# A change to a kernel

A Trainium2 kernel in Tile. Each change is traced through the code before it is run; then its result is given, and at the end why.

## The inputs

From the reference program:

~~~python
D_MODEL = 1024
BATCH = 1
SEQ = 2048
DEPTH = 1
PLE_DIM = 256
MIX_WIDTH = D_MODEL
GDN_WIDTH = MIX_WIDTH // 2
HGRN_WIDTH = MIX_WIDTH - GDN_WIDTH
HEAD_DIM = 128
GDN_HEADS = GDN_WIDTH // HEAD_DIM
HGRN_HEADS = HGRN_WIDTH // HEAD_DIM
CONV_WIDTH = 4
GDN_CHUNK = 64
HGRN_CHUNK = 16
D_FF = 4 * D_MODEL
EPS = 1e-6
OFF_GDN_QKV = 0
OFF_GDN_Z = OFF_GDN_QKV + 3 * GDN_WIDTH
OFF_GDN_A = OFF_GDN_Z + GDN_WIDTH
OFF_GDN_B = OFF_GDN_A + GDN_HEADS
OFF_HG_F = OFF_GDN_B + GDN_HEADS
OFF_HG_I = OFF_HG_F + HGRN_WIDTH
OFF_HG_Q = OFF_HG_I + HGRN_WIDTH
OFF_HG_G = OFF_HG_Q + HGRN_WIDTH
IN_COLS = OFF_HG_G + HGRN_WIDTH
kernel_name = 'hymba_gdn_hgrn2_sandwich_ple'
_drawn_inputs = setup_inputs
def setup_inputs(seed: int = 0) -> dict:
    key = jax.random.key(seed)
    ks = jax.random.split(key, 20)
    f32 = jnp.float32
    nrm = lambda k, shape, scale: scale * jax.random.normal(k, shape, f32)
    gain = lambda k, shape: 1.0 + 0.02 * jax.random.normal(k, shape, f32)
    return {
        'x': jax.random.normal(ks[0], (BATCH, SEQ, D_MODEL), f32),
        'p': jax.random.normal(ks[1], (DEPTH, BATCH, SEQ, PLE_DIM), f32),
        'pre_mix_norm': gain(ks[2], (DEPTH, D_MODEL)),
        'w_in': nrm(ks[3], (DEPTH, D_MODEL, IN_COLS), D_MODEL ** -0.5),
        'gdn_conv': nrm(ks[4], (DEPTH, CONV_WIDTH, 3 * GDN_WIDTH), CONV_WIDTH ** -0.5),
        'gdn_a_log': jnp.log(jax.random.uniform(ks[5], (DEPTH, GDN_HEADS), f32, 1.0, 16.0)),
        'gdn_dt_bias': nrm(ks[6], (DEPTH, GDN_HEADS), 0.1),
        'gdn_norm': gain(ks[7], (DEPTH, HEAD_DIM)),
        'hgrn_lb_logits': nrm(ks[8], (DEPTH, HGRN_WIDTH), 1.0),
        'hgrn_norm': gain(ks[9], (DEPTH, HEAD_DIM)),
        'w_out': nrm(ks[10], (DEPTH, MIX_WIDTH, D_MODEL), MIX_WIDTH ** -0.5),
        'post_mix_norm': gain(ks[11], (DEPTH, D_MODEL)),
        'pre_mlp_norm': gain(ks[12], (DEPTH, D_MODEL)),
        'w_mlp_up': nrm(ks[13], (DEPTH, D_MODEL, D_FF), D_MODEL ** -0.5),
        'w_mlp_down': nrm(ks[14], (DEPTH, D_FF, D_MODEL), D_FF ** -0.5),
        'post_mlp_norm': gain(ks[15], (DEPTH, D_MODEL)),
        'w_ple_proj': nrm(ks[16], (DEPTH, PLE_DIM, D_MODEL), PLE_DIM ** -0.5),
        'ple_norm': gain(ks[17], (DEPTH, D_MODEL)),
        'w_ple_gate': nrm(ks[18], (DEPTH, D_MODEL, D_MODEL), D_MODEL ** -0.5),
    }
def setup_inputs(seed=0):
    import zlib
    import numpy as np
    out = dict(_drawn_inputs(seed))
    spreads = {}
    factors = {'gdn_a_log': 4.188,
     'gdn_dt_bias': 8.0,
     'gdn_norm': 21.2,
     'hgrn_norm': 15.867,
     'post_mix_norm': 10.544,
     'pre_mlp_norm': 14.339,
     'post_mlp_norm': 18.501,
     'ple_norm': 36.394}
    for name, (base, spread) in spreads.items():
        noise = np.random.default_rng([zlib.crc32(name.encode()), seed]).standard_normal(out[name].shape)
        drawn = base * np.exp(spread * noise) if base else spread * noise
        out[name] = __import__('jax').numpy.asarray(drawn.astype(out[name].dtype))
    for name, factor in factors.items():
        out[name] = (out[name] * factor).astype(out[name].dtype)
    return out
~~~

## The kernel

This version passes the check below. Parts that the changes do not touch are left out, as marked.

~~~python
from contextlib import ExitStack
from functools import partial
import numpy as np
import concourse.bass as bass
import concourse.tile as tile
from concourse import mybir
from concourse._compat import with_exitstack
F32 = mybir.dt.float32
F32R = mybir.dt.float32r
BF16 = mybir.dt.bfloat16
U32 = mybir.dt.uint32
AF = mybir.ActivationFunctionType
ALU = mybir.AluOpType
AX = mybir.AxisListType
PSUM = bass.MemoryType.PSUM
DRAM = bass.MemoryType.DRAM
P = 128
T = 2048
D = 1024
KD = D // P
QT = 512
NQ = T // QT
NC = QT // P
FF = 4096
PLE = 256
EPS = 1e-6
LEVELS = (1, 2, 4, 8, 16, 32, 64)
SB = 32
NB = P // SB
GR = P // (NC * NB)
GC = SB // GR
R_PREMIX, R_POSTMIX, R_PREMLP, R_POSTMLP, R_PLE = 0, 8, 16, 24, 32
R_GNORM, R_HNORM, R_LB, R_CONV = 40, 41, 42, 46
N_ROWS = R_CONV + 48
C_IDENT, C_NEG, C_UNIT, C_MASK = 0, 1, 2, 3
N_CONST = C_MASK + 2 * len(LEVELS)
OUT_STEPS = (1, 5) + tuple(range(7, 15)) + (15, 25)
MLP_STEPS = (1, 5) + tuple(range(7, 25, 2))
A_STEPS = ((4, 6, 7, 9, 10, 12, 14, 16, 17, 18, 19, 20, 21, 22, 24, 26, 28, 30, 32, 34, 36)
           + tuple(range(38, 50)) + (50, 52, 54, 55, 57, 59))
I_STEPS = (22,)
B_STEPS = (24, 26, 28, 30, 32, 34, 36, 38, 40, 42, 43, 44, 45, 46, 48, 50, 51, 53, 55)
A_LAST = A_STEPS[:14] + (24, 25, 27, 28, 29, 30, 31) + tuple(range(32, 44)) + (44, 46, 48, 49, 51, 53)
B_LAST = (24, 25, 26, 27, 28, 29, 30, 31, 32, 33, 34, 35, 36, 37, 39, 41, 42, 44, 46)
LAST = 44
def constants():
    j = np.arange(P)[:, None]
    i = np.arange(P)[None, :]
    c = np.zeros((P, N_CONST, P), np.float32)
    c[:, C_IDENT] = (i == j)
    c[:, C_NEG] = np.where(j <= i, 0.0, -1e30)
    c[:, C_UNIT] = (i % SB == GC * (j % GR) + i // SB)
    for n, s in enumerate(LEVELS):
        i = np.concatenate([m * P + np.arange(P).reshape(-1, 2, s)[:, 1].reshape(-1) for m in range(NC)])[None, :]
        m = (j // (2 * s) == i % P // (2 * s)) & (j % (2 * s) < s)
        c[:, C_MASK + 2 * n : C_MASK + 2 * n + 2] = m.reshape(P, 2, P)
    return c
@with_exitstack
def trunk(ctx, tc, x, xT, pT, vecs, w_in, w_ab, gdn_a_log, gdn_dt_bias, w_out, w_up, w_down,
          w_ple, w_gate, consts, out):
    nc = tc.nc
    V, S, G, PE = nc.vector, nc.scalar, nc.gpsimd, nc.tensor
    cp = ctx.enter_context(tc.tile_pool(name="cp", bufs=1))
    ra = ctx.enter_context(tc.tile_pool(name="ra", bufs=10))
    wctx = ctx.enter_context(ExitStack())
    wp = wctx.enter_context(tc.tile_pool(name="wp", bufs=3, side="right"))
    st = ctx.enter_context(tc.tile_pool(name="st", bufs=2))
    sm = ctx.enter_context(tc.tile_pool(name="sm", bufs=3))
    dr = ctx.enter_context(tc.tile_pool(name="dr", bufs=1, space=DRAM))
    pm = ctx.enter_context(tc.tile_pool(name="pm", bufs=2, space=PSUM))
    pp = ctx.enter_context(tc.tile_pool(name="pp", bufs=4, space=PSUM))
    ph = pp
    po = ctx.enter_context(tc.tile_pool(name="po", bufs=2, space=PSUM))
    def bank(name, pool=None):
        return (pool or pm).tile([P, QT], F32, tag="ps", name=name)
    def blk(c):
        return slice(c * P, (c + 1) * P)
    mixers = ctx.enter_context(ExitStack())
    cm = mixers.enter_context(tc.tile_pool(name="cm", bufs=1))
    cst = cm.tile([P, N_CONST, P], F32, name="cst")
    rows = cp.tile([N_ROWS, P], F32, name="rows")
    dec = cp.tile([4, 2], F32, name="dec")
# ... lines 83 to 86 left out
    def over_chunks(m):
        return m[:, None, :].broadcast_to([P, NC, P])
    cols = cp.tile([P, N_ROWS], F32, name="cols")
    gate_w = cp.tile([P, 2], F32, name="gate_w")
    ple_w = cp.tile([P, KD], F32, name="ple_w")
    def col(r):
        return cols[:, r : r + 1]
    lg = cols[:, R_LB : R_LB + 4]
    lb = cp.tile([P, 4], F32, name="lb")
    lb1 = cp.tile([P, 4], F32, name="lb1")
    ha = cp.tile([P, 4], F32, name="ha")
    hna = cp.tile([P, 4], F32, name="hna")
    hb = cp.tile([P, 4], F32, name="hb")
    nexpa = cp.tile([4, 1], F32, name="nexpa")
    def vectors():
        ps = bank("ps_rows", pp)
# ... lines 103 to 116 left out
    mhalf = cp.tile([P, NC], F32, name="mhalf")
    V.memset(mhalf, -0.5)
    one = cm.tile([P, P], F32, name="one")
    ones = cp.tile([P, P], F32R, name="ones")
    V.memset(one, 1.0)
    V.tensor_copy(ones, one)
    def rsqrt(v):
        G.tensor_tensor(v, v, mhalf, ALU.pow)
    def split(t, eng, raw):
        S.activation(t[:, 0], raw, AF.Copy)
        eng.tensor_tensor(t[:, 1], raw, t[:, 0], ALU.subtract)
    def weights(name, src, k=KD):
        w = wp.tile([P, 2, k, P], F32R, tag="whl", name=f"w_{name}")
        raw = wp.tile([P, k, P], F32, tag="raw", name=f"raw_{name}", bufs=2)
        nc.sync.dma_start(raw, src)
        split(w, G, raw)
        return w
    cached, sumd = {}, {}
    def keep(key, w):
        c = dr.tile([P, 2 * KD * P], F32, name=f"cache_{key}")
        nc.sync.dma_start(c, w.bitcast(F32).rearrange("p h k n -> p (h k n)"))
        cached[key] = c
    def reload(key, name):
        w = wp.tile([P, 2, KD, P], F32R, tag="whl", name=f"w_{name}")
        nc.sync.dma_start(w.bitcast(F32).rearrange("p h k n -> p (h k n)"), cached[key])
        return w
    def gemm(ps, terms):
        n = len(terms)
        for i, (a, b) in enumerate(terms):
            PE.matmul(ps, a, b, start=i == 0, stop=i == n - 1)
    def project(ps, w, xt):
        terms = []
        for k, xk in enumerate(xt):
            terms += [(w[:, 0, k, :], xk[:, 0, :]), (w[:, 0, k, :], xk[:, 1, :]), (w[:, 1, k, :], xk[:, 0, :])]
        gemm(ps, terms)
    def operand(pool, src, name, scale=None, rsb=None, raw=None, stage=None):
        if raw is None:
            raw = stage.tile([P, QT], F32, tag="ld", name=f"raw_{name}", bufs=2)
            nc.sync.dma_start(raw, src)
        if scale is not None:
            V.scalar_tensor_tensor(raw, raw, scale, rsb, ALU.mult, ALU.mult)
        t = pool.tile([P, 2, QT], F32R, tag="ring", name=name)
        split(t, V, raw)
        return t
    def plain(t):
        return t[:, 1].bitcast(F32)
    def split_in_place(t):
        S.activation(t[:, 0], plain(t), AF.Copy)
        V.tensor_tensor(t[:, 1], plain(t), t[:, 0], ALU.subtract)
    def squares(acc, src, k, name, eng=V):
        if acc is None:
            acc = st.tile([P, QT], F32, tag="acc", name=f"acc_{name}", bufs=3)
            S.activation(acc, src, AF.Square)
        else:
            sq = st.tile([P, QT], F32, tag="sq", name=f"sq_{name}_{k}", bufs=1)
            S.activation(sq, src, AF.Square)
            eng.tensor_tensor(acc, acc, sq, ALU.add)
        return acc
    def spread(m, name):
        rd = dr.tile([1, QT], F32, name=f"rd_{name}")
        nc.sync.dma_start(rd.rearrange("o (p n) -> (o p) n", n=NC), m)
        return rd
    def spread_load(rd, name, pool=None, tag="rsb", bufs=2):
        rsb = (pool or st).tile([P, QT], F32, tag=tag, name=f"rsb_{name}", bufs=bufs)
        nc.sync.dma_start(rsb, rd.broadcast_to([P, QT]))
        return rsb
    def row_norm(acc, scale, eps, name):
        out = []
        for _ in norm_steps(acc, scale, eps, name, out.append):
            pass
        return out[0]
    def tok(q):
        return slice(q * QT, (q + 1) * QT)
    mixd = [[dr.tile([P, QT], F32, name=f"mixd{q}_{k}") for k in range(KD)] for q in range(NQ)]
    h1d = [[dr.tile([P, QT], F32, name=f"h1d{q}_{k}") for k in range(KD)] for q in range(NQ)]
    h2d = [[dr.tile([P, QT], F32, name=f"h2d{q}_{k}") for k in range(KD)] for q in range(NQ)]
    ed = [[dr.tile([P, QT], F32, name=f"ed{q}_{k}") for k in range(KD)] for q in range(NQ)]
    ple_r = [None] * NQ
    def norm_steps(acc, scale, eps, name, done, pool=None):
        hl = st.tile([P, 2, QT], F32R, tag="hl", name=f"hl_{name}", bufs=1)
        split(hl, V, acc)
        yield
        ps = bank(f"nrm_{name}", pool or pp)
        PE.matmul(ps, ones, hl[:, 0, :], start=True, stop=False)
        PE.matmul(ps, ones, hl[:, 1, :], start=False, stop=True)
        row = acc[0:1, :]
        S.activation(row, ps[0:1, :], AF.Copy)
        sd = dr.tile([1, QT], F32, name=f"sd_{name}")
        nc.sync.dma_start(sd, row)
        yield
        m = sm.tile([P, NC], F32, tag="m", name=f"m_{name}")
        nc.sync.dma_start(m, sd.rearrange("o (p n) -> (o p) n", n=NC))
        V.tensor_scalar(m, m, scale, eps, ALU.mult, ALU.add)
        rsqrt(m)
        yield
        rd = dr.tile([1, QT], F32, name=f"rd_{name}")
        nc.sync.dma_start(rd.rearrange("o (p n) -> (o p) n", n=NC), m)
        done(rd)
    def stage_ple(i, name):
        raw = wp.tile([P, KD, P], F32, tag="raw", name=f"raw_{name}", bufs=2)
        nc.sync.dma_start(raw.rearrange("p (d k) n -> p d k n", k=2),
                          w_ple[4 * i : 4 * i + 4].rearrange("d p k n -> p d k n"))
        def ready(eng):
            w = wp.tile([P, 2, KD, P], F32R, tag="whl", name=f"w_{name}")
            for half in range(2):
                sl = slice(half * KD // 2, (half + 1) * KD // 2)
                split(w[:, :, sl], eng, raw[:, sl])
            return w
        return ready
    def embed_tile(q, d, w, pt, accs, pool, bufs):
        ps = bank(f"mme_{q}_{d}")
        project(ps, w[:, :, 2 * (d % 4) : 2 * (d % 4) + 2], pt)
        e = pool.tile([P, QT], F32, tag="ld", name=f"e{q}_{d}", bufs=bufs)
        S.activation(e, ps, AF.Copy)
        accs[q] = squares(accs[q], ps, d, f"e{q}")
        return lambda: nc.sync.dma_start(ed[q][d], e)
    ctx.enter_context(tc.manual_schedule(engines={mybir.EngineType.PE}))
    x_r, xts, accs = {}, {0: []}, {0: None, 1: None}
    turn, second = [0], []
    def next_pool():
        turn[0] += 1
        return ra if (turn[0] - 1) % 28 < 10 else second[0]
    xin = {}
    def mix_operands(q):
        xin[q] = []
        for k in range(KD):
            t = next_pool().tile([P, 2, QT], F32R, tag="ring", name=f"mixT{q}_{k}")
            nc.sync.dma_start(plain(t), mixd[q][k])
            split_in_place(t)
            xin[q].append(t)
            yield
    clock, agenda = [0], {}
    def tick():
        for gen in agenda.pop(clock[0], ()):
            next(gen, None)
        clock[0] += 1
    with ExitStack() as ectx:
        es = ectx.enter_context(tc.tile_pool(name="es", bufs=1))
        with tc.manual_schedule(engines={mybir.EngineType.SP}):
            ple0 = stage_ple(0, "plea0")
            praw = [es.tile([P, 2, QT], F32, name=f"praw{q}") for q in range(2)]
            nc.sync.dma_start(praw[0], pT[:, tok(0)].rearrange("(k p) t -> p k t", p=P))
            rows4 = x[tok(0), :].rearrange("(p c) d -> p c d", c=NC)
            xs = es.tile([P, NC, D], F32, name="xs")
            for c in range(0, NC, 2):
# ... lines 262 to 265 left out
            nc.sync.dma_start(dec[:, 1:2], gdn_dt_bias.rearrange("o h -> h o"))
            nc.sync.dma_start(praw[1], pT[:, tok(1)].rearrange("(k p) t -> p k t", p=P))
            ple1 = stage_ple(1, "plea1")
            xraw = es.tile([P, KD, QT], F32, name="xraw")
            for k in range(0, KD, 2):
                nc.sync.dma_start(xraw[:, k : k + 2],
                                  xT[k * P : (k + 2) * P, tok(0)].rearrange("(k p) t -> p k t", p=P))
            nc.sync.dma_start(cst[:, C_NEG:], consts[:, C_NEG:])
            ple = [ple0(V), None]
            pts = [[operand(ra, None, f"pT{q}_{k}", raw=praw[q][:, k]) for k in range(2)] for q in range(1)]
            ss = sm.tile([P, NC], F32, tag="ss", name="ss_x0")
            for c in range(NC):
# ... lines 278 to 281 left out
            for d in range(4):
                stores.append(embed_tile(0, d, ple[0], pts[0], accs, es, 6))
                if d == 1:
                    vectors()
            pts.append([operand(ra, None, f"pT1_{k}", raw=praw[1][:, k]) for k in range(2)])
            ple[1] = ple1(V)
            x_r[0] = spread(ss, "x0")
            rsb = spread_load(x_r[0], "x0")
            for d, q in [(d, 1) for d in range(4)] + [(d, q) for d in range(4, KD) for q in range(2)]:
                stores.append(embed_tile(q, d, ple[d // 4], pts[q], accs, es, 6))
                stores.pop(0)()
                if len(xts[0]) < KD:
                    k = len(xts[0])
                    xts[0].append(operand(ra, None, f"xt0_{k}", col(R_PREMIX + k), rsb, raw=xraw[:, k]))
            for f in stores:
                f()
    with mixers as mctx:
        mp = mctx.enter_context(tc.tile_pool(name="mp", bufs=1))
        m2 = mctx.enter_context(tc.tile_pool(name="m2", bufs=2))
        def flat(t):
            return t.rearrange("p a b -> p (a b)")
        def mt(name, tag, bufs=1, shape=(P, NC, P)):
            return mp.tile(list(shape), F32, tag=tag, name=name, bufs=bufs)
        hist = mp.tile([P, 12, 3], F32, name="hist")
        bound = mp.tile([P, 12, 3], F32, name="bound")
        V.memset(bound, 0.0)
        um = {lev: mp.tile([P, NC, P], F32, name=f"um{lev}") for lev in (5, 6)}
# ... lines 309 to 311 left out
        for h in range(8):
            s0 = mp.tile([P, P], F32, tag=f"S{h}", name=f"S{h}_0", bufs=2)
            V.memset(s0, 0.0)
            state[h] = s0
        def x_scale(q):
            ss2 = sm.tile([P, 2, NC], F32, tag="ss2", name=f"ss2_x{q}")
            rows4 = x[tok(q), :].rearrange("(p c) d -> p c d", c=NC)
            for c in range(NC):
                for a in range(2):
                    t = m2.tile([P, QT], F32, tag="ld", name=f"xs{q}_{c}_{a}", bufs=2)
                    nc.sync.dma_start(t, rows4[:, c, a * QT : (a + 1) * QT])
                    S.activation(t, t, AF.Square, accum_out=ss2[:, a, c : c + 1])
                    yield
            ss = sm.tile([P, NC], F32, tag="ss", name=f"ss_x{q}")
            V.tensor_tensor(ss, ss2[:, 0, :], ss2[:, 1, :], ALU.add)
            V.tensor_scalar(ss, ss, 1.0 / D, EPS, ALU.mult, ALU.add)
            rsqrt(ss)
            yield
            x_r[q] = spread(ss, f"x{q}")
        def stage(name, src, k=KD):
            raw = wp.tile([P, k, P], F32, tag="raw", name=f"raw_{name}", bufs=2)
            nc.sync.dma_start(raw, src)
            def ready():
                w = wp.tile([P, 2, k, P], F32R, tag="whl", name=f"w_{name}")
                split(w, G, raw)
                return w
            return ready
        def decays(ps, q):
            gb = mt(f"gb_{q}", "gb", 1, (36, QT))
            sp = m2.tile([4, QT], F32, tag="tmp", name=f"sp_{q}")
            se = m2.tile([4, QT], F32, tag="th", name=f"se_{q}")
            S.activation(sp, ps[0:4, :], AF.Identity, bias=dec[:, 1:2])
            V.memset(gb, 0.0)
            S.activation(gb[32:36, :], ps[32:36, :], AF.Tanh, scale=0.5)
            V.tensor_scalar(gb[32:36, :], gb[32:36, :], 0.5, 0.5, ALU.mult, ALU.add)
            V.scalar_tensor_tensor(se, sp, -1.0, sp, ALU.mult, ALU.max)
            S.activation(se, se, AF.Exp, scale=-1.0)
            S.activation(se, se, AF.Ln, bias=1.0)
            V.scalar_tensor_tensor(sp, sp, 0.0, se, ALU.max, ALU.add)
            V.tensor_scalar(sp, sp, nexpa, None, ALU.mult)
            for c in range(NC):
                V.tensor_tensor_scan(gb[0:4, blk(c)], one[0:4, :], sp[:, blk(c)], 0.0, ALU.mult, ALU.add)
            gd = dr.tile([4, QT], F32, name=f"gd{q}")
            decay[q] = [gd, None]
            yield
            nc.sync.dma_start(gd, gb[0:4, :])
            ps = bank(f"ps_gb_{q}", ph)
            for c in range(NC):
                PE.transpose(ps[:, c * 36 : (c + 1) * 36], gb[:, blk(c)], ident[:36, :36])
            gcol = sm.tile([P, NC, 36], F32, tag="gcol", name=f"gcol_{q}", bufs=2)
            V.tensor_copy(gcol.rearrange("p c n -> p (c n)"), ps[:, : NC * 36])
            decay[q][1] = gcol
        def silu2(dst, src, name):
            th = m2.tile([P, QT], F32, tag="th", name=f"th_{name}")
            S.activation(th, src, AF.Tanh, scale=0.5)
            V.scalar_tensor_tensor(dst, th, 1.0, src, ALU.add, ALU.mult)
        def boundary():
            w = cols[:, R_CONV : R_CONV + 36].rearrange("p (t j) -> p t j", t=3)
            V.tensor_tensor(bound, hist, w[:, 0, :, None].broadcast_to([P, 12, 3]), ALU.mult)
            for tap, n in ((1, 2), (2, 1)):
                t = sm.tile([P, 12, n], F32, tag="bt", name=f"bt{tap}", bufs=1)
                V.tensor_tensor(t, hist[:, :, tap:], w[:, tap, :, None].broadcast_to([P, 12, n]), ALU.mult)
                V.tensor_tensor(bound[:, :, :n], bound[:, :, :n], t, ALU.add)
        def conv_silu(ps, j, name, tag, bufs):
            acc = m2.tile([P, QT], F32, tag="tmp", name=f"acc_{name}")
            S.activation(acc, ps, AF.Copy, scale=col(R_CONV + 36 + j))
            for tap in range(3):
                w, d = col(R_CONV + tap * 12 + j), 3 - tap
                V.scalar_tensor_tensor(acc[:, d:], ps[:, : QT - d], w, acc[:, d:], ALU.mult, ALU.add)
            V.tensor_tensor(acc[:, :3], acc[:, :3], bound[:, j, :], ALU.add)
            S.activation(hist[:, j, :], ps[:, QT - 3 :], AF.Copy)
            y = m2.tile([P, QT], F32, tag=tag, name=f"y_{name}", bufs=bufs)
            silu2(y, acc, name)
            return y
        def turned(src, name, pool=None):
            ps = bank(f"t_{name}", pool)
            for c in range(NC):
                PE.transpose(ps[:, blk(c)], src[:, blk(c)], ident)
            return ps
        def gate(ps, n, name):
            th = m2.tile([P, QT], F32, tag="th", name=f"th_{name}")
            zt = m2.tile([P, QT], F32, tag="zt", name=f"zt_{name}", bufs=4)
            S.activation(th, ps, AF.Tanh, scale=0.5)
            S.activation(zt, ps, AF.Copy, scale=gate_w[:, n : n + 1])
            V.scalar_tensor_tensor(zt, th, 1.0, zt, ALU.add, ALU.mult)
            return zt
        def finish(q, h, pso, zt, extra, eps, n):
            og = st.tile([P, QT], F32, tag="late", name=f"og_{n}")
            sq = st.tile([P, QT], F32, tag="acc", name=f"osq_{n}", bufs=3)
            S.activation(sq, pso, AF.Square, scale=P ** -0.5)
            V.tensor_tensor(og, pso, zt, ALU.mult)
            if extra is not None:
                V.tensor_tensor(sq, sq, extra, ALU.add)
            rd = []
            yield from norm_steps(sq, 1.0, eps, n, rd.append)
            yield
            rsb = spread_load(rd[0], n)
            V.tensor_tensor(og, og, rsb, ALU.mult)
            yield
            nc.sync.dma_start(mixd[q][h], og)
        def gdn_mixer(q, h, live):
            n = f"g{q}_{h}"
            gd, gcol = decay[q]
            gc = gcol[:, :, h : h + 1].rearrange("p c o -> p (c o)")
            beta = gcol[:, :, 32 + h : 33 + h].rearrange("p c o -> p (c o)")
            gf = mt(f"gf_{n}", "gf")
            nc.sync.dma_start(flat(gf), gd[h : h + 1, :].broadcast_to([P, QT]))
            yield
            cd = sm.tile([P, NC], F32, tag="cd", name=f"cd_{n}")
            tail = sm.tile([P, NC], F32, tag="tail", name=f"tail_{n}")
            glast = gf[:, :, P - 1]
            S.activation(cd, glast, AF.Exp)
            V.tensor_tensor(tail, glast, gc, ALU.subtract)
            S.activation(tail, tail, AF.Exp)
            e = mt(f"e_{n}", "e")
            for c in range(NC):
                V.scalar_tensor_tensor(e[:, c, :], gf[:, c, :], gc[:, c : c + 1], negm, ALU.subtract, ALU.add)
            S.activation(e, e, AF.Exp)
            S.activation(gf, gf, AF.Exp)
            yield
            kT = live.pop("k")
            ssk = sm.tile([P, NC], F32, tag="ssk", name=f"ssk_{n}")
            rk = sm.tile([P, NC], F32, tag="rk", name=f"rk_{n}")
            cc = sm.tile([P, NC], F32, tag="cc", name=f"cc_{n}")
            ncc = sm.tile([P, NC], F32, tag="ncc", name=f"ncc_{n}")
            inv = sm.tile([P, NC], F32, tag="inv", name=f"inv_{n}")
            psk = turned(kT, f"k{n}", pp)
            ktail = mt(f"kt_{n}", "ktail", 2)
            for c in range(NC):
                junk = m2.tile([P, P], BF16, tag="jk", name=f"jk_{n}_{c}")
                S.activation(junk, psk[:, blk(c)], AF.Square, accum_out=ssk[:, c : c + 1])
                S.activation(ktail[:, c, :], psk[:, blk(c)], AF.Copy, scale=tail[:, c : c + 1])
            V.tensor_scalar(ssk, ssk, 4 * EPS, None, ALU.add)
            V.tensor_copy(rk, ssk)
# ... lines 446 to 451 left out
            yield
            qT = live.pop("q")
            q2 = m2.tile([P, QT], F32, tag="q2", name=f"q2_{n}")
            S.activation(q2, qT, AF.Square, scale=(EPS * P) ** 0.5)
            u = mt(f"u_{n}", "u")
            qk = mt(f"qk_{n}", "qk", 2)
            for c in range(0, NC, 2):
                ps = bank(f"kk_{n}_{c}", pp).rearrange("p (a b i) -> p a b i", a=2, b=2)
                for a in range(2):
                    sl = blk(c + a)
                    PE.matmul(ps[:, a, 0, :], kT[:, sl], kT[:, sl], start=True, stop=True)
                    PE.matmul(ps[:, a, 1, :], kT[:, sl], qT[:, sl], start=True, stop=True)
# ... lines 464 to 466 left out
                V.tensor_tensor(qk[:, c : c + 2, :], ps[:, :, 1, :], e[:, c : c + 2, :], ALU.mult)
            V.tensor_tensor(kT, kT, flat(gf), ALU.mult)
            V.tensor_tensor(qT, qT, flat(gf), ALU.mult)
            kg, qg = kT, qT
            yield
            psv = turned(live.pop("v"), f"v{n}", pp)
            vt = mt(f"vt_{n}", "vt", 2)
            S.activation(flat(vt), psv, AF.Copy)
            ud = dr.tile([NC, NB, SB, SB], F32, name=f"ud_{n}")
            for b in range(NB):
                sl = slice(b * SB, (b + 1) * SB)
                nc.sync.dma_start(ud[:, b].rearrange("c j i -> j c i"), u[sl, :, sl])
            yield
            sys = mt(f"sys_{n}", "sys", 1, (P, SB, SB))
            nc.sync.dma_start(
                flat(sys), ud.rearrange("c b j i -> (c b) (j i)")[:, None, :].broadcast_to([NC * NB, GR, SB * SB]))
            pr = mt(f"pr_{n}", "pr", 1, (P, GC, SB))
            xs = mt(f"xs_{n}", "xs", 1, (P, GC, SB))
            V.tensor_copy(pr, unit)
            V.tensor_copy(xs[:, :, 0:1], unit[:, :, 0:1])
            for i in range(1, SB):
                V.tensor_tensor(pr[:, :, 0:i], xs[:, :, 0:i], sys[:, None, 0:i, i].broadcast_to([P, GC, i]), ALU.mult)
                V.tensor_reduce(xs[:, :, i], pr[:, :, 0 : i + 1], AX.X, ALU.add)
                if i % 4 == 3:
                    yield
            xd = dr.tile([NC, NB, SB, SB], F32, name=f"xd_{n}")
            nc.sync.dma_start(xd.rearrange("c b (g j) i -> (c b g) (j i)", g=GR), flat(xs))
            yield
            xx = mt(f"xx_{n}", "xx", 1, (P, NC, 2 * P))
            G.memset(xx[:, :, P:], 0.0)
            for b in range(NB):
# ... lines 498 to 502 left out
            for lev in (5, 6):
# ... lines 504 to 508 left out
                for c in range(NC):
                    PE.matmul(psp[:, blk(c)], um[lev][:, c, :], xx[:, c, :P], start=True, stop=True)
                pt = m2.tile([P, NC, P], F32, tag="pt", name=f"pt_{n}_{lev}", bufs=1)
                S.activation(flat(pt), psp, AF.Copy)
                yield
                if lev == 5:
                    for c2 in range(0, NC, 2):
                        psd = bank(f"psd_{n}_{lev}_{c2}", pp)
                        for c in (c2, c2 + 1):
                            o = (c - c2) * 2 * P
                            PE.matmul(psd[:, o : o + P], xx[:, c, P:], pt[:, c, :], start=True, stop=True)
                            PE.matmul(psd[:, o + P : o + 2 * P], pt[:, c, :], xx[:, c, P:],
                                      start=True, stop=True)
                        w = flat(xx[:, c2 : c2 + 2, :])
                        V.tensor_tensor(w, w, psd, ALU.add)
                else:
                    psd = bank(f"psd_{n}_{lev}", pp)
                    for c in range(NC):
                        PE.matmul(psd[:, blk(c)], pt[:, c, :], xx[:, c, P:], start=True, stop=True)
                    V.tensor_tensor(xx[:, :, P:], xx[:, :, P:], psd.rearrange("p (c n) -> p c n", n=P), ALU.add)
            yield
            pso = bank(f"pso_{n}", po)
            for c in range(NC):
# ... lines 532 to 534 left out
                r = m2.tile([P, P], F32, tag="r", name=f"r_{n}_{c}", bufs=1)
# ... lines 536 to 539 left out
                w = m2.tile([P, P], F32, tag="w", name=f"w_{n}_{c}")
# ... lines 541 to 544 left out
                s2 = mp.tile([P, P], F32, tag=f"S{h}", name=f"S_{n}_{c}", bufs=2)
# ... lines 546 to 551 left out
        def hgrn_mixer(q, h, live):
# ... lines 553 to 561 left out
            g = f
            for lev, s in enumerate(LEVELS):
                ps = bank(f"at_{n}_{lev}", ph)[:, : QT // 2]
                gv = g.rearrange("p (n two) -> p n two", two=2)
# ... lines 566 to 568 left out
                for c in range(NC):
                    odd = qv[:, c * nb // NC : (c + 1) * nb // NC, 1, :]
                    PE.matmul(ps[:, c * P // 2 : (c + 1) * P // 2], k[:, blk(c)], odd, start=True, stop=True)
                V.tensor_tensor(qv[:, :, 1, :], qv[:, :, 1, :],
                                gv[:, :, 0:1].broadcast_to([P, nb, s]), ALU.mult)
                V.tensor_tensor(kv[:, :, 0, :], kv[:, :, 0, :],
                                gv[:, :, 1:2].broadcast_to([P, nb, s]), ALU.mult)
                av = flat(att).rearrange("p (n two s) -> p n two s", two=2, s=s)[:, :, 1, :]
                V.copy_predicated(av, mask[lev].rearrange("p (n s) -> p n s", s=s).bitcast(U32),
                                  ps.rearrange("p (n s) -> p n s", s=s))
                g2 = mt(f"gg_{n}_{lev}", f"gg{lev}", 1, (P, nb))
                V.tensor_tensor(g2, gv[:, :, 0], gv[:, :, 1], ALU.mult)
                g = g2
                yield
            kt = mt(f"hk_{n}", "hkt")
            S.activation(flat(kt), turned(k, f"hk{n}", ph), AF.Copy)
            yield
            pso = bank(f"pso_{n}", po)
            for c in range(NC):
# ... lines 588 to 590 left out
                s2 = mp.tile([P, P], F32, tag=f"S{4 + h}", name=f"S_{n}_{c}", bufs=2)
                V.scalar_tensor_tensor(s2, s, g[:, c : c + 1], pss[:, :P], ALU.mult, ALU.add)
                PE.matmul(pso[:, blk(c)], s, qq[:, blk(c)], start=True, stop=False)
                PE.matmul(pso[:, blk(c)], v[:, c, :], att[:, c, :], start=False, stop=True)
                state[4 + h] = s2
                yield
            yield from finish(q, 4 + h, pso, zt, None, 4 * EPS, n)
        def to_k(ps, q, h, g, b):
            g["k"] = conv_silu(ps, 4 + h, f"kg{q}_{h}", "kT", 2)
        def to_q(ps, q, h, g, b):
            g["q"] = conv_silu(ps, h, f"qg{q}_{h}", "qT", 2)
        def to_v(ps, q, h, g, b):
            g["v"] = conv_silu(ps, 8 + h, f"vg{q}_{h}", "vT", 1)
        def to_z(ps, q, h, g, b):
            g["z"] = gate(ps, 0, f"zg{q}_{h}")
        def to_f(ps, q, h, g, b):
            n = f"h{q}_{h}"
            th = m2.tile([P, QT], F32, tag="th", name=f"th_{n}")
            S.activation(th, ps, AF.Tanh, scale=0.5)
            f = m2.tile([P, QT], F32, tag="f", name=f"f_{n}", bufs=1)
            k = m2.tile([P, QT], F32, tag="k", name=f"k_{n}")
            V.tensor_scalar(f, th, ha[:, h : h + 1], hb[:, h : h + 1], ALU.mult, ALU.add)
            V.tensor_scalar(k, th, hna[:, h : h + 1], ha[:, h : h + 1], ALU.mult, ALU.add)
            b["f"], b["k"] = f, k
        def to_i(ps, q, h, g, b):
            iT = m2.tile([P, QT], F32, tag="tmp", name=f"iT_h{q}_{h}")
            S.activation(iT, ps, AF.Copy)
            b["i"] = iT
        def turn_i(q, h, b):
            n = f"h{q}_{h}"
            v = m2.tile([P, NC, P], F32, tag="v", name=f"v_{n}", bufs=2)
            S.activation(flat(v), turned(b.pop("i"), f"i{n}", ph), AF.Copy)
            b["v"] = v
            yield
        def to_hq(ps, q, h, g, b):
            qq = m2.tile([P, QT], F32, tag="q", name=f"q_h{q}_{h}")
            silu2(qq, ps, f"qh{q}_{h}")
            b["q"] = qq
        def to_hg(ps, q, h, g, b):
            b["z"] = gate(ps, 1, f"gh{q}_{h}")
        KINDS = ((4, to_k), (0, to_q), (8, to_v), (12, to_z), (16, to_f), (20, to_i), (24, to_hq), (28, to_hg))
        decay = {}
        works = []
        def at(t, gen, offsets):
            for o in offsets:
                agenda.setdefault(t + o, []).append(gen)
        def call(t, fn):
            def once():
                fn()
                yield
            at(t, once(), (0,))
        STEPS = SPT = 3
        for q in range(NQ):
            works.append((f"ab{q}", "ab", w_ab, q, None, None, None, None))
            for h in range(4):
                g, b = {}, {}
                t = SPT * len(works)
                for j, then in KINDS:
                    works.append((f"{j}_{q}_{h}", f"in{j + h}", w_in[j + h], q, h, then, g, b))
                a_steps, b_steps = (A_LAST, B_LAST) if (q, h) == (NQ - 1, 3) else (A_STEPS, B_STEPS)
                at(t, gdn_mixer(q, h, g), a_steps)
                at(t, turn_i(q, h, b), I_STEPS)
                at(t, hgrn_mixer(q, h, b), b_steps)
        last = t + LAST
        staged, split_w = {}, {}
        def stage_work(j):
            if j < len(works) and works[j][3] == 0:
                staged[j] = stage(works[j][0], works[j][2])
        def split_work(j):
            if j < len(works):
                split_w[j] = staged.pop(j)() if j in staged else reload(works[j][1], works[j][0])
        def keep_work(j):
            if works[j][3] == 0:
                keep(works[j][1], split_w[j])
        def load_x(q):
            rsb = spread_load(x_r[q], f"x{q}", m2, "rsx", 1)
            xts[q] = []
            for k in range(KD):
                xts[q].append(operand(ra, xT[blk(k), tok(q)], f"xt{q}_{k}", col(R_PREMIX + k), rsb, stage=m2))
                yield
        def down_sums(g):
            a = [wp.tile([P, 2, QT], F32, tag="raw", name=f"wd{g}_{i}", bufs=2) for i in range(2)]
            for i in range(2):
                nc.sync.dma_start(a[i].rearrange("p c n -> p (c n)"), w_down[blk(g + i * FF // P // 2), :])
            yield
            (a11, a21), (a12, a22) = ((t[:, 0], t[:, 1]) for t in a)
            V.tensor_tensor(a22, a22, a21, ALU.add)
            V.tensor_tensor(a21, a11, a21, ALU.subtract)
            yield
            V.tensor_tensor(a11, a22, a11, ALU.subtract)
            V.tensor_tensor(a12, a12, a11, ALU.subtract)
            yield
            for i, names in enumerate((("2", "3"), ("4", "1"))):
                c = dr.tile([P, 2 * QT], F32, name=f"sumd{g}_{i}")
                nc.sync.dma_start(c, a[i].rearrange("p c n -> p (c n)"))
                for k, n in enumerate(names):
                    sumd[n, g] = c, k
        per_q = SPT * (1 + 8 * 4)
        for g in range(FF // P // 2):
            at(per_q + 6 + 18 * g, down_sums(g), (0, 4, 6, 10))
        for q in range(1, NQ):
            at(per_q * (q - 1) + 30, x_scale(q), range(0, 20, 2))
            at(per_q * q, load_x(q), (-6, -4) + (-1,) * 6)
            call(per_q * q, boundary)
        for q in range(2):
            at(0, norm_steps(accs[q], 1.0 / D, EPS, f"e{q}", partial(ple_r.__setitem__, q)),
               [4 * q + i for i in (0, 2, 4, 5)])
        with tc.manual_schedule(engines={mybir.EngineType.SP}):
            stage_work(0)
            stage_work(1)
            split_work(0)
            stage_work(2)
            split_work(1)
            for j, (name, key, src, q, h, then, g, b) in enumerate(works):
# ... lines 705 to 707 left out
                ps = bank(f"mm_{name}")
                w, xt = split_w.pop(j), xts[q]
                terms = []
                for k, xk in enumerate(xt):
                    terms += [(w[:, 0, k, :], xk[:, 0, :]), (w[:, 0, k, :], xk[:, 1, :]), (w[:, 1, k, :], xk[:, 0, :])]
                nt = len(terms)
                for s in range(SPT):
                    for i in range(s * nt // SPT, (s + 1) * nt // SPT):
                        PE.matmul(ps, *terms[i], start=i == 0, stop=i == nt - 1)
                    if s == SPT - 1:
                        if h is None:
                            at(clock[0], decays(ps, q), (0, 2, 3))
                        else:
                            then(ps, q, h, g, b)
                    tick()
            qs = (2, 3)
            ple = [stage_ple(i, f"pleb{i}") for i in range(2)]
            pts = {q: [operand(ra, pT[blk(k), tok(q)], f"pT{q}_{k}", stage=m2) for k in range(2)] for q in qs}
            ple = [w(G) for w in ple]
            fill = [(q, d) for d in range(KD) for q in qs]
            accs, store = {q: None for q in qs}, None
            at(clock[0], mix_operands(0), range(5, 21, 2))
            while clock[0] <= last:
                if fill:
                    q, d = fill.pop(0)
                    new = embed_tile(q, d, ple[d // 4], pts[q], accs, m2, 2)
                    if store:
                        store()
                    store = new
                    if d == KD - 1:
                        at(clock[0], norm_steps(accs[q], 1.0 / D, EPS, f"e{q}", partial(ple_r.__setitem__, q)),
                           [1 + 3 * (q - 2) + i for i in (0, 2, 4, 5)])
                elif store:
# ... lines 741 to 743 left out
    second.append(ctx.enter_context(tc.tile_pool(name="rb", bufs=18, reuse_waits="tile")))
    f2 = ctx.enter_context(tc.tile_pool(name="f2", bufs=1, reuse_waits="tile"))
    octx = ctx.enter_context(ExitStack())
    tp = octx.enter_context(tc.tile_pool(name="tp", bufs=2, reuse_waits="tile"))
    beat = [0]
    def later(gen, offsets):
        for o in offsets:
            agenda.setdefault(clock[0] + o, []).append(gen)
    def mm(ps, a, b, start, stop):
        if beat[0] % 8 == 0:
            tick()
        beat[0] += 1
        PE.matmul(ps, a, b, start=start, stop=stop)
    def product(ps, w, xt, start=True, stop=True):
        terms = []
        for wk, xk in zip(w, xt):
            terms += [(wk[0], xk[:, 0, :]), (wk[0], xk[:, 1, :]), (wk[1], xk[:, 0, :])]
        n = len(terms)
        for i, (a, b) in enumerate(terms):
            mm(ps, a, b, start and i == 0, stop and i == n - 1)
    def columns(*tiles):
        return [(t[:, 0, k, :], t[:, 1, k, :]) for t in tiles for k in range(t.shape[2])]
    def ytile(name):
        return f2.tile([P, QT], F32, tag="y", name=name, bufs=16)
    def late(src, name):
        t = st.tile([P, QT], F32, tag="late", name=name)
        nc.sync.dma_start(t, src)
        return t
    h1_r = [None] * NQ
    def rstd_steps(acc, scale, eps, name, done, pool=None, home=None, wait=False):
        hl = st.tile([P, 2, QT], F32R, tag="hl", name=f"hl_{name}", bufs=1)
        split(hl, V, acc)
        yield
        ps = bank(f"nrm_{name}", pool or pp)
        PE.matmul(ps, ones, hl[:, 0, :], start=True, stop=False)
        PE.matmul(ps, ones, hl[:, 1, :], start=False, stop=True)
        r = home() if home else st.tile([P, QT], F32, tag="rsb", name=f"r_{name}", bufs=2)
        t = st.tile([P, QT], F32, tag="sq", name=f"rr_{name}", bufs=1)
        V.tensor_scalar(acc, ps, scale, eps, ALU.mult, ALU.add)
        S.activation(r, acc, AF.Ln)
        S.activation(r, r, AF.Exp, scale=-0.5)
        S.activation(t, r, AF.Square)
        V.tensor_tensor(t, t, acc, ALU.mult)
# ... lines 787 to 791 left out
    def row_of(rows, q):
        def store(r):
            rows[q] = dr.tile([1, QT], F32, name=f"row{len(kept_rows)}")
            kept_rows.append(rows[q])
            nc.sync.dma_start(rows[q], r[0:1, :])
        return store
    kept_rows = []
    def residual(q, y_of, rsb, skip, gain, dst, name, sums=None):
        xk = late(skip(0), f"x{name}{q}_0")
        y = y_of(0)
        total, put = None, None
        for d in range(KD):
# ... lines 804 to 806 left out
            if d + 1 < KD:
                nxt, ynxt = late(skip(d + 1), f"x{name}{q}_{d + 1}"), y_of(d + 1)
            V.scalar_tensor_tensor(y, y, col(gain + d), rsb, ALU.mult, ALU.mult)
            V.tensor_tensor(y, y, xk, ALU.add)
            put = dst[d], y
# ... lines 812 to 817 left out
    def normed(q, ys, acc, skip, gain, dst, name, sums=None, pool=None):
        rd = []
        yield from rstd_steps(acc, 1.0 / D, EPS, f"{name}{q}", rd.append, pool)
        total = yield from residual(q, lambda d: ys[d], rd[0], skip, gain, dst, name, sums)
        if sums is not None:
            yield from rstd_steps(total, 1.0 / D, EPS, f"{sums}{q}", partial(h1_r.__setitem__, q), pool,
                                  lambda: tp.tile([P, QT], F32, tag="rsn", name=f"rn{q}"))
    o_r = {}
    def passed(q):
        rsb = spread_load(o_r[q], f"po{q}")
        def y_of(d):
            y = ytile(f"yp{q}_{d}")
            nc.sync.dma_start(y, yod[q][d])
            return y
        total = yield from residual(q, y_of, rsb, lambda d: xT[blk(d), tok(q)], R_POSTMIX, h1d[q], "p", "h")
        yield from rstd_steps(total, 1.0 / D, EPS, f"h{q}", row_of(h1_r, q), po, wait=True)
    yod = {q: [dr.tile([P, QT], F32, name=f"yod{q}_{d}") for d in range(KD)] for q in (2, 3)}
    def run(gen):
        for _ in gen:
            pass
    tops = {}
    def moving(half, n, k, raw):
        x = next_pool().tile([P, 2, QT], F32R, tag="ring", name=f"t{n}_{half}_{k}")
        split(x, V, raw)
        tops[half][n].append(x)
    def start_operands(half):
        tops[half] = {n: [] for n in ("11", "3", "1", "2", "21", "4", "22")}
    first_b = {}
    def early_operands():
        start_operands(0)
        for k in range(KD // 2):
            for n, kk in (("11", k), ("21", k + KD // 2)):
                b = first_b[kk] = ytile(f"be_{kk}")
                nc.sync.dma_start(b, h1d[0][kk])
                V.scalar_tensor_tensor(b, b, col(R_PREMLP + kk), h1_r[0], ALU.mult, ALU.mult)
                moving(0, n, k, b)
                yield
    def up_operands(half, rsb):
        qs = (2 * half, 2 * half + 1)
        early = half in tops
# ... lines 858 to 887 left out
    def once(make):
        kept = []
        def get():
            if not kept:
                kept.append(make())
            return kept[0]
        return get
    order = [(q, d) for q in range(NQ) for d in range(KD)]
    staged, ready = {}, {}
    def stage_out(j):
        if j < len(order) and order[j][0] < RAW:
            raw = wp.tile([P, KD, P], F32, tag="raw", name=f"raw_out{j}", bufs=2)
            nc.sync.dma_start(raw, w_out[order[j][1]])
            staged[j] = raw
    def ready_out(j):
        if j >= len(order):
            return
        if j not in staged:
            ready[j] = reload(f"out{order[j][1]}", f"out{j}")
            return
        ready[j] = wp.tile([P, 2, KD, P], F32R, tag="whl", name=f"w_out{j}")
        split(ready[j], G if order[j][0] == 0 else V, staged.pop(j))
        if order[j][0] == 0:
            keep(f"out{order[j][1]}", ready[j])
    RAW = 3
# ... lines 913 to 918 left out
    for j, (q, d) in enumerate(order):
# ... lines 920 to 934 left out
        ps = bank(f"mmo_{q}_{d}", pp)
        product(ps, columns(ready.pop(j)), xin[q])
        y = ytile(f"yo{q}_{d}") if q < 2 else tp.tile([P, QT], F32, tag="stg", name=f"yo{q}_{d}")
# ... lines 938 to 950 left out
    bp = ctx.enter_context(tc.tile_pool(name="bp", bufs=10, side="right", reuse_waits="tile"))
    def block(name):
        return bp.tile([P, 2, KD // 2, P], F32R, tag="blk", name=name)
    NG = FF // P // 2
# ... lines 955 to 963 left out
        def to(k, raw):
            x[k] = block(f"wu{k}_{n}")
            split(x[k].rearrange("p h k n -> p h (k n)"), V, raw)
# ... lines 967 to 985 left out
    STRASSEN_DOWN = True
    hidd = {}
    def keep_hidden(half, g, n, t):
        hidd[half, n, g] = dr.tile([P, QT], F32, name=f"hid{n}_{half}_{g}")
        nc.sync.dma_start(hidd[half, n, g], t)
    def down_quadrant(i, j, g):
        return w_down[blk(g + NG * j), i * D // 2 : (i + 1) * D // 2]
# ... lines 993 to 1012 left out
        def add(new, old, ps):
            if old != new:
                c[new] = ytile(f"u{new}_{n}")
            V.tensor_tensor(c[new], c[old], ps, ALU.add)
# ... lines 1017 to 1059 left out
    if STRASSEN_DOWN:
        DOWN = (("11", "11"), ("12", "21"), ("2", "2"), ("3", "3"), ("22", "4"), ("1", "1"), ("4", "22"))
    else:
        DOWN = (("11", "11"), ("12", "21"), ("21", "11"), ("22", "21"), ("11", "12"), ("12", "22"), ("21", "12"),
                ("22", "22"))
    ND = len(DOWN) * NG
    LOOK = 3
    ring = {}
    def down_pair(half, j):
# ... lines 1069 to 1072 left out
        a = bp.tile([P, 2, QT], F32R, tag="blk", name=f"da_{half}_{j}")
# ... lines 1074 to 1080 left out
        b = bp.tile([P, 2, QT], F32R, tag="blk", name=f"db_{half}_{j}")
# ... lines 1082 to 1084 left out
        ring[half, j] = a, b
    def down_pairs(half):
        for j in range(LOOK):
            down_pair(half, j)
            yield
# ... lines 1090 to 1093 left out
        def close(s, tiles):
            for d, t in enumerate(tiles):
                acc[s] = squares(acc[s], t, f"{len(y)}_{d}", f"y{qs[s]}", G)
        def end(s, pool):
            ys = y["11"] + y["21"] if s == 0 else y["12"] + y["22"]
            later(normed(qs[s], ys, acc[s], lambda d, q=qs[s]: h1d[q][d], R_POSTMLP, h2d[qs[s]], "y", pool=pool),
                  MLP_STEPS)
        def copies(ps, n):
            y[n] = [ytile(f"y{n}_{half}_{d}") for d in range(4)]
            for t, b in zip(y[n], ps):
                S.activation(t, b, AF.Copy)
        def sums(ps, n, m):
            new = y[m] if n == m else [ytile(f"y{n}_{half}_{d}") for d in range(4)]
            for t, u, b in zip(new, y[m], ps):
                V.tensor_tensor(t, u, b, ALU.add)
            y[n] = new
# ... lines 1110 to 1156 left out
    def gate_operands(q):
        xin[q] = []
        for k in range(KD):
            t = next_pool().tile([P, 2, QT], F32R, tag="ring", name=f"h2T{q}_{k}")
            nc.sync.dma_start(plain(t), h2d[q][k])
            split_in_place(t)
            xin[q].append(t)
            yield
    gated = {}
    def gate_weights(half, d):
        if d >= KD:
            half, d = half + 1, d - KD
        if half > 1:
            return
        gated[half, d] = []
        for k in range(2):
            raw = ytile(f"rg_{half}_{d}_{k}")
            nc.sync.dma_start(raw.rearrange("p (k n) -> p k n", n=P), w_gate[d][:, k * KD // 2 : (k + 1) * KD // 2])
            t = block(f"wg_{half}_{d}_{k}")
            split(t.rearrange("p h k n -> p h (k n)"), V, raw)
            gated[half, d].append(t)
    def first_gates():
        for d in range(2):
            gate_weights(0, d)
            yield
# ... lines 1182 to 1218 left out
    def embedded(q, d, rsb):
        t = bp.tile([P, 2, QT], F32, tag="blk", name=f"eg{q}_{d}")
        nc.sync.dma_start(t[:, 0], ed[q][d])
        V.scalar_tensor_tensor(t[:, 0], t[:, 0], ple_w[:, d : d + 1], rsb, ALU.mult, ALU.mult)
        return t
    rsb = {q: spread_load(ple_r[q], f"pg{q}", None, "acc", 3) for q in (0, 1)}
# ... lines 1225 to 1257 left out
def tiles(w):
    k, n = w.shape
    return w.reshape(k // P, P, n // P, P).transpose(2, 1, 0, 3)
def kernel(x, p, pre_mix_norm, w_in, gdn_conv, gdn_a_log, gdn_dt_bias, gdn_norm, hgrn_lb_logits,
# ... lines 1262 to 1282 left out
    for name, v in given:
        v = np.ascontiguousarray(v)
        arrays[f"in_{name}_dram"] = v
        args.append(nc.dram_tensor(f"in_{name}_dram", v.shape, mybir.dt.from_np(v.dtype),
                                   kind="ExternalInput").ap())
    args.append(nc.dram_tensor("out_0_dram", (D, T), F32, kind="ExternalOutput").ap())
# ... lines 1289 to 1293 left out
~~~

## The check

Each version is built for the chip and then run in the instruction-level simulator with its race detector on. The run must end, and the outputs must be finite and agree with the reference within bounds. A version can fail by a data race, a semaphore race, a deadlock, NaN or inf, wrong values, a read of memory that it has not written, or a refusal by the build. The simulator fills memory that was never written with NaN and refuses most reads of bytes that still belong to an earlier tile. Tile gives a tile its slot at its first write; tiles of one tag take their slots in the order in which the code first writes them, while other ready work may be reordered; a deadlock over slots is found when the kernel is built.

## Change 1, to the kernel above

~~~diff
--- before.py
+++ after.py
@@ -36,7 +36,7 @@
 N_CONST = C_MASK + 2 * len(LEVELS)
 OUT_STEPS = (1, 5) + tuple(range(7, 15)) + (15, 25)
 MLP_STEPS = (1, 5) + tuple(range(7, 25, 2))
-A_STEPS = ((4, 6, 7, 9, 10, 12, 14, 16, 17, 18, 19, 20, 21, 22, 24, 26, 28, 30, 32, 34, 36)
+A_STEPS = ((3, 6, 7, 9, 10, 12, 14, 16, 17, 18, 19, 20, 21, 22, 24, 26, 28, 30, 32, 34, 36)
            + tuple(range(38, 50)) + (50, 52, 54, 55, 57, 59))
 I_STEPS = (22,)
 B_STEPS = (24, 26, 28, 30, 32, 34, 36, 38, 40, 42, 43, 44, 45, 46, 48, 50, 51, 53, 55)
@@ -355,6 +355,7 @@
             decay[q] = [gd, None]
             yield
             nc.sync.dma_start(gd, gb[0:4, :])
+            yield
             ps = bank(f"ps_gb_{q}", ph)
             for c in range(NC):
                 PE.transpose(ps[:, c * 36 : (c + 1) * 36], gb[:, blk(c)], ident[:36, :36])
@@ -411,12 +412,12 @@
             nc.sync.dma_start(mixd[q][h], og)
         def gdn_mixer(q, h, live):
             n = f"g{q}_{h}"
-            gd, gcol = decay[q]
+            gf = mt(f"gf_{n}", "gf")
+            nc.sync.dma_start(flat(gf), decay[q][0][h : h + 1, :].broadcast_to([P, QT]))
+            yield
+            gcol = decay[q][1]
             gc = gcol[:, :, h : h + 1].rearrange("p c o -> p (c o)")
             beta = gcol[:, :, 32 + h : 33 + h].rearrange("p c o -> p (c o)")
-            gf = mt(f"gf_{n}", "gf")
-            nc.sync.dma_start(flat(gf), gd[h : h + 1, :].broadcast_to([P, QT]))
-            yield
             cd = sm.tile([P, NC], F32, tag="cd", name=f"cd_{n}")
             tail = sm.tile([P, NC], F32, tag="tail", name=f"tail_{n}")
             glast = gf[:, :, P - 1]
@@ -664,10 +665,37 @@
                 keep(works[j][1], split_w[j])
         def load_x(q):
             rsb = spread_load(x_r[q], f"x{q}", m2, "rsx", 1)
+            raws = {}
+            def load(k):
+                raws[k] = m2.tile([P, QT], F32, tag="ld", name=f"raw_xt{q}_{k}", bufs=2)
+                nc.sync.dma_start(raws[k], xT[blk(k), tok(q)])
+            def scale(k):
+                V.scalar_tensor_tensor(raws[k], raws[k], col(R_PREMIX + k), rsb, ALU.mult, ALU.mult)
+            def ready(k):
+                t = ra.tile([P, 2, QT], F32R, tag="ring", name=f"xt{q}_{k}")
+                split(t, V, raws.pop(k))
+                xts[q].append(t)
             xts[q] = []
-            for k in range(KD):
-                xts[q].append(operand(ra, xT[blk(k), tok(q)], f"xt{q}_{k}", col(R_PREMIX + k), rsb, stage=m2))
+            for k in (0, 1):
+                load(k)
+            yield
+            for k in (2, 4):
+                t = wp.tile([P, 2, QT], F32, tag="raw", name=f"raw_xt{q}_{k}", bufs=2)
+                nc.sync.dma_start(t, xT[k * P : (k + 2) * P, tok(q)].rearrange("(k p) t -> p k t", p=P))
+                raws[k], raws[k + 1] = t[:, 0], t[:, 1]
+            for k in (0, 1):
+                scale(k)
+                ready(k)
+                load(k + 6)
                 yield
+            for k in range(2, KD):
+                scale(k)
+                if k % 2:
+                    yield
+            for k in range(2, KD):
+                ready(k)
+                if k % 2:
+                    yield
         def down_sums(g):
             a = [wp.tile([P, 2, QT], F32, tag="raw", name=f"wd{g}_{i}", bufs=2) for i in range(2)]
             for i in range(2):
@@ -686,11 +714,12 @@
                 for k, n in enumerate(names):
                     sumd[n, g] = c, k
         per_q = SPT * (1 + 8 * 4)
-        for g in range(FF // P // 2):
-            at(per_q + 6 + 18 * g, down_sums(g), (0, 4, 6, 10))
+        starts = [per_q * q + (5, 6, 6)[q - 1] + 16 * i for q in (1, 2, 3) for i in range((6, 5, 5)[q - 1])]
+        for g, t in enumerate(starts):
+            at(t, down_sums(g), (0, 4, 6, 9) if g == 5 else (0, 4, 6, 10))
         for q in range(1, NQ):
             at(per_q * (q - 1) + 30, x_scale(q), range(0, 20, 2))
-            at(per_q * q, load_x(q), (-6, -4) + (-1,) * 6)
+            at(per_q * q, load_x(q), range(-9, 0))
             call(per_q * q, boundary)
         for q in range(2):
             at(0, norm_steps(accs[q], 1.0 / D, EPS, f"e{q}", partial(ple_r.__setitem__, q)),
@@ -716,7 +745,7 @@
                         PE.matmul(ps, *terms[i], start=i == 0, stop=i == nt - 1)
                     if s == SPT - 1:
                         if h is None:
-                            at(clock[0], decays(ps, q), (0, 2, 3))
+                            at(clock[0], decays(ps, q), (0, 2, 4, 5))
                         else:
                             then(ps, q, h, g, b)
                     tick()
~~~

### Trace

1. The hunks, in order.
 - `A_STEPS` first entry 4 becomes 3 (also through `A_STEPS[:14]` in `A_LAST`). It moves the first segment of `gdn_mixer`, which writes tag `gf`.
 - `decays`: a second `yield` between the store to `gd` and the transposes into `ps_gb` (pool `pp`) that make `gcol`.
 - `gdn_mixer`: reads `decay[q][0]` before its first yield and `decay[q][1]` after it.
 - `load_x`: nine segments. Raws 0, 1, 6 and 7 use m2 tag `ld` (2 slots). Raws 2 to 5 use two `[P, 2, QT]` tiles of wp tag `raw` (2 slots). Outputs go to ra tag `ring` (10 slots).
 - `down_sums` gets new start clocks, and offsets (0, 4, 6, 9) for g = 5. `load_x` gets `range(-9, 0)`.
 - `decays` gets offsets (0, 2, 4, 5).

2. Clock arithmetic. Work j covers clocks 3j to 3j+2, and `per_q` = 3·33 = 99. The ab work of q is j = 33q, and `decays` is registered at 99q+2, before that clock's `tick()`. Its segments run at 99q+2 (sets `decay[q] = [gd, None]`), 99q+4 (stores `gd`) and 99q+6 (writes `gcol`, sets `decay[q][1]`). The call at 99q+7 finds a finished generator, and `next(gen, None)` absorbs that.

3. Does the mixer read `gd` or `gcol` too early? For h = 0, t = 99q+3. Segment 0 is at t+3 = 99q+6 and reads only `decay[q][0]`; the store was traced at 99q+4. At clock 99q+6 the mixer stands before `decays` in the agenda list, since it was registered earlier, but it does not need `gcol`. Segment 1 is at t+6 = 99q+9 and takes `gcol = decay[q][1]`, set at 99q+6. The number of yields in `gdn_mixer` is unchanged. `k` arrives at t+2 and is popped at t+7; `q` arrives at t+5 and is popped at t+10.

4. Tag `gf` has one slot. The new tile for h+1 comes at t+24+3 = t+27, while the last printed use of the old one, `V.tensor_tensor(qT, qT, flat(gf), ALU.mult)`, is at t+10. Some lines of `gdn_mixer` are left out, so nothing is claimed about those. The `ps_gb` bank is filled and read by `tensor_copy` in one segment, so it is not held over a yield.

5. Segments of `load_x(q)`, at offsets from 99q:
 - -9: `rsb`, load 0 and 1.
 - -8: the two `raw` tiles; scale and ready 0; load 6.
 - -7: scale and ready 1; load 7.
 - -6, -5, -4: scale pairs (2,3), (4,5), (6,7).
 - -3, -2, -1: ready pairs (2,3), (4,5), (6,7).
 That makes nine segments for nine offsets. All eight entries are in `xts[q]`, in order, before work 33q reads them. `x_r[q]` is set by the tenth segment of `x_scale`, at 99(q-1)+48, so `rsb` has its source.

6. Could `ring` run dry? With eight old operands live, two slots are free, for k = 0 and 1. The last work of the old q runs 24 terms, 8 per clock. At -3 the terms 0 to 7 are traced, so old operands 0 and 1 are finished and serve new 2 and 3. At -2 terms to 15 are traced, so old 2 to 4 are finished. At -1 all are. Every release is a matmul traced before the write that needs it.

7. Tag `ld`: load 6 takes the slot of raw 0 after `ready(0)`, and load 7 that of raw 1. `x_scale(q+1)` starts at 99q+30, so it does not meet them. Sources and shapes agree: `xT[k * P : (k + 2) * P, tok(q)]` rearranged is [128, 2, 512], and each half is 2 KiB per partition. Each `raw` tile is 4 KiB, the same as `[P, 8, P]` in F32, so the tag does not grow.

8. Tag `raw` for q = 1. The wp tiles are requested at clock 91. Only works with q = 0 use `stage`, the last being j = 32. The loop lines that stage and split are left out; the priming calls leave 0 and 1 split and 2 staged before j = 0, which suggests that 32 is split at clock 90. No finding is rested on this. The slots go back through `ready(3)` at 96 and `ready(5)` at 97, before the first `down_sums` at 104.

9. Starts of `down_sums`:
 - q = 1: 104, 120, 136, 152, 168, 184.
 - q = 2: 204, 220, 236, 252, 268.
 - q = 3: 303, 319, 335, 351, 367.
 Sixteen values, equal to FF/P/2 = 16, so each g is covered. Successive starts are 16 apart and each group closes after 10, so neighbours within a q do not overlap.

10. Do they overlap `load_x`? For q = 3, `load_x` asks for `raw` at 297-8 = 289, and g = 10 stored at 278. For q = 2, it asks at 198-8 = 190. Group g = 5 starts at 184 and runs at 184, 188, 190 and 193. Segment 184 writes both slots: `a = [wp.tile(... tag="raw" ..., bufs=2) for i in range(2)]`. Segment 193 holds the last reads of those tiles: `nc.sync.dma_start(c, a[i].rearrange("p c n -> p (c n)"))`. So at 190 both slots of `raw` belong to `wd5_0` and `wd5_1`.

11. Can the stores of 193 go ahead of the load of 190? Both are `nc.sync` DMAs, and the whole work loop lies under `with tc.manual_schedule(engines={mybir.EngineType.SP})`, so SP keeps the code's order. The load into `raw_xt2_2` needs the slot of `wd5_0`. That slot is released only after all accessors of `wd5_0`, including the store, and the store stands behind that load on SP. The Trainium skill's DMA page says that a DMA engine does not wait on semaphores: the wait sits on the issuing sequencer before dispatch, so a blocked load holds everything behind it on SP. The cycle is: load of `raw_xt2_2`, release of `wd5_0`, store of `sumd5_0`, the same load.

12. Would the 9 in place of 10 for g = 5 avoid it? It moves the store from 194 to 193, still three clocks after 190. A third slot would break the cycle, but both requests carry `bufs=2`. No other tag can serve the load, and the tiles of one tag are first written in code order.

13. Weighing. The changes to `decays`, `gdn_mixer`, `ring` and `ld` close on counted clocks. The `raw` tag in `load_x(2)` against `down_sums(5)` forms a slot cycle independent of timing, because SP's order is fixed. It should be met when the kernel is built, before any data is computed. The forecast is a deadlock.

Verdict before the run: it deadlocks (chance of passing: 6 in 100).

### Result

The version deadlocked.

~~~text
DeadlockException: Deadlock detected!
Tile gb_3_9306 (needed by I-9310, InstMemset from kernel.py::344) is waiting for a slot of tag 'gb' of pool 'mp' (bufs=1); all of that tag's slots are held by gb_2_6370.
Tile xx_g1_3_6354 (needed by I-6355, InstMemset from kernel.py::497) is waiting for a slot of tag 'xx' of pool 'mp' (bufs=1); all of that tag's slots are held by xx_g1_2_5611.
Tile xs_g2_0_6814 (needed by I-6816, InstTensorCopy from kernel.py::487) is waiting for a slot of tag 'xs' of pool 'mp' (bufs=1); all of that tag's slots are held by xs_g1_3_5983.
Tile raw_xt2_2_6046 (needed by I-6047, InstDMACopy from kernel.py::684) is waiting for a slot of tag 'raw' of pool 'wp' (bufs=2); all of that tag's slots are held by wd5_0_5886, wd5_1_5887.
Tile pr_g2_1_7512 (needed by I-7514, InstTensorCopy from kernel.py::486) is waiting for a slot of tag 'pr' of pool 'mp' (bufs=1); all of that tag's slots are held by pr_g2_0_6813.
If the tiles on a line above must be live at the same time, raise bufs= for their tag or give some of them another tag.
  line 1318, in kernel: with tile.TileContext(nc) as tc:
~~~

## Trying a fix

Steps 10 and 11 found it: `raw_xt2_2`, requested at clock 190 from `kernel.py::684`, needs a `raw` slot while `wd5_0` and `wd5_1` hold both. Their stores stand at 193 behind that load on SP. Group 5 must close before 190.

~~~diff
--- before.py
+++ after.py
@@ -715,5 +715,5 @@
                     sumd[n, g] = c, k
         per_q = SPT * (1 + 8 * 4)
-        starts = [per_q * q + (5, 6, 6)[q - 1] + 16 * i for q in (1, 2, 3) for i in range((6, 5, 5)[q - 1])]
+        starts = [per_q * q + (5, 6, 6)[q - 1] + (15, 16, 16)[q - 1] * i for q in (1, 2, 3) for i in range((6, 5, 5)[q - 1])]
         for g, t in enumerate(starts):
             at(t, down_sums(g), (0, 4, 6, 9) if g == 5 else (0, 4, 6, 10))
~~~

The first six groups start at 104, 119, 134, 149, 164 and 179. Group 4 closes at 174 and group 5 at 188, so both stores precede the load at 190 on SP. The other starts, the count of 16 and the space stay as they were. The remaining risk is a fault this deadlock hid, perhaps in left-out lines or in the new split of `decays`; the printed clocks show none. Chance of passing: 88 in 100.

The patched version passed the check.

The run confirms that closing group 5 at 188 removes the slot cycle; the patched version was not run on a chip. The patch cures the fault for the check and keeps the new `load_x`; it gives up only one clock of spacing between q=1 groups. "Group 5 must close before 190" is too strict: `down_sums` is registered before `load_x`, so its last segment at 190 would still be traced first.

## Why change 1 failed

The deciding rule is that a tile's slot is released only after its last access, so on an in-order queue that access cannot stand behind the load that waits for the slot. It comes from the slot rule and the code's manual SP order. Before the change `load_x` staged its raws through `stage=m2` in tag `ld`, so it never asked for the `raw` slots that `down_sums` held.

On a chip. The build stops while the instructions are being ordered, so no program exists and nothing reaches a chip.

The trace in hindsight. The forecast was right, and steps 10 and 11 decided it.

Step 9 is false in "each group closes after 10": g = 5 closes after 9, at 193.

Step 8 guessed at left-out staging lines but rested nothing on them. Step 4 left `gf` open over left-out lines. The patched version keeps both arrangements, which settles these doubts for the check.

To carry over. When a generator on a clock agenda starts to borrow a pool tag that another one holds over several segments, list request and last-use clocks of both for each round. Where one in-order queue carries both the first write that waits for a slot and the last access that frees that slot, the last access must come first.
